# Two hybrid transformer layers with attention, SSD, PEER, mixer and FFN

A Trainium2 kernel in Tile, and a series of changes to it. Each change is traced through the code, then its result is given.

The kernel splits the F32 operands of most of its weight matmuls into a rounded `hi` part and a remainder `lo`, and `mm3` adds three products of these parts in PSUM; weights stream in by DMA through three-slot buffers, widened in some stages, and are split on `S`, `V` and `G`. In the PEER stage `u_blocks` computes 128 blocks of Gelu activations into the tiles `A`, and blocks not yet written serve as scratch for the scores `sc`, for `topk` and for the modulation generator `ada0`. The generators `topk`, `ada0` and `gates` are stepped between the blocks, so the order in which the code issues the steps and the blocks decides who uses a block first. The framework derives every semaphore from the reads and writes of each tile, and a pool gives each tag a fixed number of slots that are freed after a tile's last access. `norm_T` scales rows by a reciprocal root mean square and transposes them on `P` into `hi` and `lo` operands.

## The inputs

The reference program's inputs, by name, type and shape:

~~~text
x: float32 [1, 256, 1024]
norm1_g: float32 [1, 1024]
w_in: float32 [1, 1024, 11296]
q_norm_g: float32 [1, 64]
k_norm_g: float32 [1, 64]
conv_w: float32 [1, 4, 4096]
conv_b: float32 [1, 4096]
dt_bias: float32 [1, 32]
a_log: float32 [1, 32]
d_skip: float32 [1, 32]
ssd_norm_g: float32 [1, 2048]
w_attn_o: float32 [1, 1024, 1024]
w_ssd_o: float32 [1, 2048, 1024]
w_out: float32 [1, 1024, 1024]
norm2_g: float32 [1, 1024]
w_peer_q: float32 [1, 1024, 2048]
peer_keys1: float32 [1, 8, 128, 128]
peer_keys2: float32 [1, 8, 128, 128]
peer_u: float32 [1, 16384, 1024]
peer_v: float32 [1, 16384, 1024]
c_2: float32 [1, 1024]
ctx_2: float32 [1, 256, 1024]
c_ctx_2: float32 [1024]
ada_w_2: float32 [2, 1024, 6144]
ada_b_2: float32 [2, 6144]
norm_mix_w_2: float32 [2, 1024]
norm_ffn_w_2: float32 [2, 1024]
ev_w_in_2: float32 [1, 1024, 4096]
ev_w_out_2: float32 [1, 1024, 1024]
na_rpb_2: float32 [1, 8, 15, 31]
hg_lb_logits_2: float32 [2, 2, 512]
hg_norm_w_2: float32 [1, 512]
od_w_in_2: float32 [1, 1024, 3072]
od_conv_w_2: float32 [1, 3, 1024]
od_conv_b_2: float32 [1, 1024]
od_w_out_2: float32 [1, 1024, 1024]
ffn_w_up_2: float32 [2, 1024, 5632]
ffn_conv_w_2: float32 [2, 3, 2816]
ffn_conv_b_2: float32 [2, 2816]
ffn_w_down_2: float32 [2, 2816, 1024]
final_norm_w_2: float32 [1024]
~~~

## The kernel

This version passes the check below. Parts that the changes do not touch are left out, as marked.

~~~python
import itertools
from contextlib import ExitStack
import numpy as np
import concourse.bass as bass
from concourse import mybir
F32 = mybir.dt.float32
F32R = mybir.dt.float32r
BF = mybir.dt.bfloat16
I32 = mybir.dt.int32
U32 = mybir.dt.uint32
AF = mybir.ActivationFunctionType
OP = mybir.AluOpType
AX = mybir.AxisListType
D = 1024
T = 256
EPS = 1e-6
NEG = -1e30
FF = 2816
def constants():
    i = np.arange(128)
    t = np.arange(T)
    dist = np.concatenate([i[:, None] - t[None, :128], 128 + i[:, None] - t[None, :]], 1).astype(np.float32)
# ... lines 23 to 34 left out
    win = np.tile(win, (2, 1))
    rowmask = (i[:, None] // 32 == np.arange(4)[None, :]).astype(np.float32)
    sel = np.tile(np.eye(32, dtype=np.float32), (3, 1))
# ... lines 38 to 53 left out
def program(tc, I, out, C, taps=None, upto=99):
    nc = tc.nc
    taps = taps or {}
    V, S, G, P, Q = nc.vector, nc.scalar, nc.gpsimd, nc.tensor, nc.sync
    def tap(name, ap):
        if name in taps:
            Q.dma_start(taps[name], ap)
    top = ExitStack()
    cst = top.enter_context(tc.tile_pool(name="cst", bufs=1, reuse_waits="tile"))
    psp = top.enter_context(tc.tile_pool(name="psp", bufs=2, space=bass.MemoryType.PSUM))
    stream = top.enter_context(tc.tile_pool(name="stream", bufs=3, reuse_waits="tile"))
    keep = top.enter_context(tc.tile_pool(name="keep", bufs=1, reuse_waits="tile"))
    class _W:
        pool = None
        def tile(self, *a, **k):
            return self.pool.tile(*a, **k)
    wrk = _W()
    mm_tags = [("mm",), 0]
    def ps_mm(shape=(128, 256)):
        mm_tags[1] += 1
        tag = mm_tags[0][mm_tags[1] % len(mm_tags[0])]
        return psp.tile(list(shape), F32, name=tag, bufs=4 if tag == "acc" else 2)
    def ps_tr(shape):
        return psp.tile(list(shape), F32, name="tr", bufs=2)
    def ps_acc(shape=(128, 512)):
        return psp.tile(list(shape), F32, name="acc", bufs=4)
    x0 = I["x"].rearrange("b (n p) d -> p (b n) d", p=128)
    ident = cst.tile([128, 128], F32, name="ident")
# ... lines 82 to 100 left out
    cols = cst.tile([128, pos], F32, name="cols")
    def load_stage(i, eng):
        st = wrk.tile([128, 128], F32, name="t256", bufs=3)
# ... lines 104 to 112 left out
    def put_stage(i, st, n):
        pt = ps_tr((128, 128))
        P.transpose(pt[:, :n], st[:n, :], ident[:n, :n])
        V.tensor_copy(cols[:, starts[i]:starts[i] + n], pt[:, :n])
    def col(name, i=0, n=1):
        key, idx = name.rstrip("0123456789"), name[len(name.rstrip("0123456789")):]
        stride = {"cw": (32,), "ab": (48, 8), "nm": (8,), "nf": (8,), "fw": (66, 22), "fb": (22,), "ow": (8,),
                  "lb": (8,)}.get(key, ())
        if name in colpos:
            key, idx = name, ""
        p = colpos[key] + sum(int(d) * w for d, w in zip(idx, stride)) + i
        return cols[:, p:p + n]
    ones = cst.tile([128, 8], F32, name="ones")
    V.memset(ones, 1.0)
    csil = cst.tile([128, 2, 8], F32, name="csil")
    def prepare_cols():
        for w, nm_ in enumerate(("c", "cc")):
            S.activation(csil[:, w], col(nm_, 0, 8), AF.Tanh, scale=0.5)
            V.scalar_tensor_tensor(csil[:, w], csil[:, w], 1.0, col(nm_, 0, 8), op0=OP.add, op1=OP.mult)
            V.tensor_scalar(csil[:, w], csil[:, w], 0.5, None, op0=OP.mult)
        V.tensor_scalar(col("cw", 0, 128), col("cw", 0, 128), 0.5, None, op0=OP.mult)
        V.tensor_scalar(col("cb", 0, 32), col("cb", 0, 32), 0.5, None, op0=OP.mult)
    rowed = {slot: nc.dram_tensor(f"row_{slot}", (8, 128), F32, kind="Internal").ap()
             for slot in (0, 2, 3, 5, 6, 8, 9, 11, 12, "s0", "s1", "s2", "s3", "s4")}
    msc = cst.tile([128, 5, 8], F32, name="msc")
    mods = cst.tile([128, 14, 8], F32, name="mods")
    def ada(l, chunks, width, raws, accs, prods):
        rawc, prodc, accc = itertools.cycle(raws), itertools.cycle(prods), itertools.cycle(accs)
        for j, dests in chunks:
            acc_ = [next(accc) for _ in dests]
            for k in range(8):
                for o in range(0, D, width):
                    raw = next(rawc)
                    Q.dma_start(raw, I["ada_w_2"][l, k * 128:(k + 1) * 128, j * D + o:j * D + o + width])
                    for (slot, w), a in zip(dests, acc_):
                        a = a[:, o:o + width]
                        if k == 0:
                            S.activation(a, raw, AF.Copy, scale=csil[:, w, k:k + 1])
                        else:
                            t = next(prodc)
                            S.activation(t, raw, AF.Copy, scale=csil[:, w, k:k + 1])
                            G.tensor_tensor(a, a, t, op=OP.add)
                        yield
            yield
            for (slot, w), a in zip(dests, acc_):
                pt = ps_tr((128, 8))
                for c in range(8):
                    P.matmul(pt[:, c:c + 1], a[:, c * 128:c * 128 + 128], ones[:, 0:1], start=True, stop=True)
                V.tensor_tensor(mods[:, slot], pt, col(f"ab{l}{j}", 0, 8), op=OP.add)
            yield
            for slot, w in dests:
                to_row(slot, mods[:, slot])
    def to_row(slot, src):
        if slot in rowed:
            pt = ps_tr((8, 128))
            P.transpose(pt, src, ident)
            row8 = cst.tile([8, 128], F32, name="row8", bufs=2)
            V.tensor_copy(row8, pt)
            Q.dma_start(rowed[slot], row8)
    def row(dst, slot):
        Q.dma_start(dst, bass.AP(tensor=rowed[slot].tensor, offset=0, ap=[[0, 128], [1, D]]))
    def bcast_row(ap, n):
        return bass.AP(tensor=ap.tensor, offset=ap.offset, ap=[[0, 128], [1, n]])
    pool_every = [0, 0]
    after = []
    def held():
        st = ExitStack()
        for ins in after:
            st.enter_context(tc.issue_after(ins.ins))
        return st
    def split(raw, hi, lo, weights=False):
        S.activation(hi, raw, AF.Copy)
        eng = V
        if weights and pool_every[0]:
            pool_every[1] += 1
            eng = V if pool_every[1] % pool_every[0] else G
        eng.tensor_tensor(lo, raw, hi.bitcast(F32), op=OP.subtract)
    def mm3(ps, a, b, start, stop):
        ah, al = a
        bh, bl = b
        P.matmul(ps, ah, bh, start=start, stop=False)
        P.matmul(ps, ah, bl, start=False, stop=False)
        P.matmul(ps, al, bh, start=False, stop=stop)
    turns = {}
    def widen(pool=None, raw=0, parts=0):
        for kind, n in (("wraw", raw), ("whi", parts), ("wlo", parts)):
            turns[kind] = itertools.cycle([(pool, kind + "x", n)] * n + [(stream, kind, 3)] * 3)
    widen()
    def buf(kind):
        pool, name, n = next(turns[kind])
        return pool.tile([128, 1024], F32 if kind == "wraw" else F32R, name=name, bufs=n)
    def unit(dram):
        raw = buf("wraw")
        if len(dram.shape) == 3:
            raw = raw[:, :dram.shape[1] * dram.shape[2]].rearrange("p (k c) -> p k c", k=dram.shape[1])
        Q.dma_start(raw, dram)
        return raw
    def hilo():
        return buf("whi"), buf("wlo")
# ... lines 212 to 220 left out
    def load_dn(W, k0, gate=None, n=2, bufs=()):
        units = []
        for u in range(n):
            raw = unit(W[(k0 + u) * 128:(k0 + u + 1) * 128])
            hi, lo = bufs[u] if u < len(bufs) else hilo()
            with held():
                if gate is not None:
                    G.tensor_tensor(raw, raw, gate, op=OP.mult)
                split(raw, hi, lo, gate is None)
            units.append((hi, lo))
        return units
    def up_T(units, cg, h, ps, k0=0, nk=8, start=True, stop=True):
        for k in range(nk):
            hi, lo = units[k // 4]
            cs = slice(cg * 128, cg * 128 + 128)
            mm3(ps, (hi[:, k % 4, cs], lo[:, k % 4, cs]), (h[0][:, k0 + k], h[1][:, k0 + k]),
                start and k == 0, stop and k == nk - 1)
    def up_N(units, tt, h, ps):
        for k in range(8):
            hi, lo = units[k // 4]
            ts = slice(tt * 128, tt * 128 + 128)
            mm3(ps, (h[0][:, k, ts], h[1][:, k, ts]), (hi[:, k % 4], lo[:, k % 4]), k == 0, k == 7)
    def down(units, hk, acc, start, stop, free=False, tts=(0, 1)):
# ... lines 244 to 247 left out
        def emit():
            for tt, u, halves in steps:
                hi, lo = units[u]
                ts = slice(tt * 128, tt * 128 + 128)
                ah, al = hk[u][0][:, ts], hk[u][1][:, ts]
                st_, sp_ = start and u == 0, stop and u == n - 1
                for hf in halves:
                    fs = slice(hf * 512, hf * 512 + 512)
                    P.matmul(acc[tt][hf], ah, hi[:, fs], start=st_, stop=False, skip_group_check=free)
                    P.matmul(acc[tt][hf], ah, lo[:, fs], start=False, stop=False, skip_group_check=free)
                for hf in halves:
                    fs = slice(hf * 512, hf * 512 + 512)
                    P.matmul(acc[tt][hf], al, hi[:, fs], start=False, stop=sp_ and not free, skip_group_check=free)
        if stop:
            with tc.manual_schedule(engines={mybir.EngineType.PE}):
# ... lines 263 to 265 left out
    def start_acc(acc, x, stop=False):
        for tt in range(2):
            for hf in range(2):
                P.matmul(acc[tt][hf], ident, x[:, tt, hf * 512:hf * 512 + 512], start=True, stop=stop)
    def new_acc():
        return [[ps_acc() for _ in range(2)] for _ in range(2)]
    def rsqrt(v, mul, add):
        n = v.shape[-1]
        V.tensor_scalar(v, v, mul, add, op0=OP.mult, op1=OP.add)
        t = wrk.tile([128, 2, n], F32, name=f"rq{n}")
        y = wrk.tile([128, n], F32, name=f"ry{n}")
# ... lines 277 to 281 left out
            V.scalar_tensor_tensor(v if it == 2 else y, t[:, 1], 1.5, y, op0=OP.add, op1=OP.mult)
    def warm(src):
        S.activation(wrk.tile([128, 1], F32, name="warm"), src, AF.Sqrt, scale=0.0, bias=ones[:, 0:1])
    def rms_rstd(src, eps=EPS, also=None):
        ss = wrk.tile([128, 2], F32, name="ss", bufs=4)
        for hf in range(2):
            S.activation(wrk.tile([128, 512], BF, name="junk"), src(hf), AF.Square, accum_out=ss[:, hf:hf + 1])
            if also:
                also(hf)
        V.tensor_scalar(ss[:, 0:1], ss[:, 0:1], 1.0 / D, eps, op0=OP.mult, op1=OP.add)
        S.activation(ss[:, 1:2], ss[:, 1:2], AF.Sqrt, scale=1.0 / D, bias=ss[:, 0:1])
        V.reciprocal(ss[:, 1:2], ss[:, 1:2])
        return ss[:, 1:2]
    def norm_T(src, h, scale, shift=None, scr=None, eps=EPS):
        fs = [slice(0, 512), slice(512, 1024)]
        for tt in range(2):
            ts = slice(tt * 128, tt * 128 + 128)
            t = scr[tt] if scr else wrk.tile([128, D], F32, name="scr")
            rs = rms_rstd(lambda hf: src(tt, hf), eps, shift is not None and
                          (lambda hf: V.tensor_tensor(t[:, fs[hf]], src(tt, hf), scale[:, fs[hf]], op=OP.mult)))
            for hf in range(2):
                if shift is None:
                    V.scalar_tensor_tensor(t[:, fs[hf]], src(tt, hf), rs, scale[:, fs[hf]], op0=OP.mult, op1=OP.mult)
                else:
                    V.scalar_tensor_tensor(t[:, fs[hf]], t[:, fs[hf]], rs, shift[:, fs[hf]], op0=OP.mult, op1=OP.add)
            for hf in range(2):
                pt = ps_tr((128, 4, 128))
                for k in range(4):
                    P.transpose(pt[:, k], t[:, hf * 512 + k * 128:hf * 512 + k * 128 + 128], ident)
                ks = slice(4 * hf, 4 * hf + 4)
                last = [S.activation(h[0][:, ks, ts], pt, AF.Copy),
                        V.tensor_tensor(h[1][:, ks, ts], pt, h[0][:, ks, ts].bitcast(F32), op=OP.subtract)]
        after[:] = last
    def halves(x):
        return lambda tt, hf: x[:, tt, hf * 512:hf * 512 + 512]
    def nat_T(src, h, nchunk, scale=None):
        for c in range(nchunk):
            pt = ps_tr((128, 256))
            for tt in range(2):
                P.transpose(pt[:, tt * 128:tt * 128 + 128], src(tt, c), ident)
            if scale is None:
                S.activation(h[0][:, c], pt, AF.Copy)
                V.tensor_sub(h[1][:, c], pt, h[0][:, c].bitcast(F32))
            else:
                raw = wrk.tile([128, 256], F32, name="t256", bufs=3)
                S.activation(raw, pt, AF.Copy, scale=scale(c))
                V.tensor_copy(h[0][:, c], raw)
                V.tensor_sub(h[1][:, c], raw, h[0][:, c].bitcast(F32))
    def mix(main, side, per=1):
        for _ in main:
            for _ in range(per):
                next(side, None)
        for _ in side:
            pass
    b1 = ExitStack()
    late = b1.enter_context(tc.tile_pool(name="late1", bufs=1, reuse_waits="tile"))
    mem = b1.enter_context(tc.tile_pool(name="mem1", bufs=1, reuse_waits="tile"))
    wrk.pool = b1.enter_context(tc.tile_pool(name="wrk1", bufs=2, reuse_waits="tile"))
    widen(b1.enter_context(tc.tile_pool(name="str1", bufs=1, reuse_waits="tile")), 2, 1)
    Win = I["w_in"][0]
    x = mem.tile([128, 4, D], F32, name="xs")
# ... lines 343 to 349 left out
    h1 = (mem.tile([128, 8, T], F32R, name="h1h"), mem.tile([128, 8, T], F32R, name="h1l"))
# ... lines 351 to 353 left out
    alibi = mem.tile([128, 384], F32, name="alibi")
    G.dma_start(alibi, C["alibi"])
    causf = wrk.tile([128, 128], F32, name="t256", bufs=3)
    G.dma_start(causf, C["causal"])
    caus = mem.tile([128, 128], BF, name="caus")
    V.tensor_copy(caus, causf)
    dtw = late.tile([128, 4 * D], F32, name="xdt")
    tri = dtw[:, 0:128]
    V.tensor_scalar(tri, causf, 1.0, 0.0, op0=OP.add, op1=OP.max)
    identb = mem.tile([128, 128], BF, name="identb")
    V.tensor_copy(identb, ident)
    self_ = wrk.tile([96, 32], F32, name="t256", bufs=3)
    G.dma_start(self_, C["sel"])
    selb = mem.tile([96, 32], BF, name="selb")
    V.tensor_copy(selb, self_)
    dtb = mem.tile([32, 1], F32, name="dtb")
    G.dma_start(dtb, I["dt_bias"].rearrange("a h -> h a"))
    alog = mem.tile([128, 32], F32, name="alog")
    S.dma_start(alog, bcast_row(I["a_log"], 32))
    dsk = mem.tile([128, 32], F32, name="dsk")
    G.dma_start(dsk, bcast_row(I["d_skip"], 32))
    mm_tags[0] = ("mm", "mm", "acc")
    qkT = late.tile([128, 2, 8, T], F32, name="A16")
    vN = late.tile([128, 2, D], F32, name="B8")
    for which in range(2):
        qn = keep.tile([128, 2, D], F32, name="C8")
        r16 = wrk.tile([128, 2, 16], F32, name="r16")
        for pc in range(4):
            un = load_up(Win, which * D + pc * 256)
            for tt in range(2):
# ... lines 384 to 386 left out
                sq = wrk.tile([128, 256], F32, name="t256", bufs=3)
                S.activation(sq, ps, AF.Square)
                V.tensor_reduce(r16[:, tt, pc * 4:pc * 4 + 4], sq.rearrange("p (h d) -> p h d", d=64), axis=AX.X, op=OP.add)
        if which == 0:
            put_stage(0, *st1)
            put_stage(1, *st2)
            prepare_cols()
        rsqrt(r16.rearrange("p a b -> p (a b)"), 1.0 / 64, EPS)
        for tt in range(2):
            r3 = qn[:, tt].rearrange("p (h d) -> p h d", d=64)
            V.tensor_tensor(r3, r3, r16[:, tt].unsqueeze(2).to_broadcast([128, 16, 64]), op=OP.mult)
        for c in range(8):
# ... lines 399 to 403 left out
            else:
                S.activation(qkT[:, 1, c], pt, AF.Copy, scale=col("kn"))
    for pc in range(4):
        un = load_up(Win, 2 * D + pc * 256)
# ... lines 408 to 413 left out
    atn = keep.tile([128, 2, D], F32, name="C8")
    def attention():
        slopes = np.exp2(-8.0 * np.arange(1, 17, dtype=np.float32) / np.float32(16)).astype(np.float32)
        def weights(h):
            r = slice(64 * (h % 2), 64 * (h % 2) + 64)
            qh = qkT[r, 0, h // 2]
            kh = qkT[r, 1, h // 2]
            sc = ps_acc((128, 384))
            P.matmul(sc[:, 0:128], qh[:, 0:128], kh[:, 0:128], start=True, stop=True)
            P.matmul(sc[:, 128:384], qh[:, 128:256], kh, start=True, stop=True)
            s = wrk.tile([128, 384], F32, name="s")
            V.scalar_tensor_tensor(s, alibi, float(slopes[h]), sc, op0=OP.mult, op1=OP.add)
            nm = wrk.tile([128, 2], F32, name="nm")
            V.tensor_reduce(nm[:, 0:1], s[:, 0:128], axis=AX.X, op=OP.max, negate=True)
            V.tensor_reduce(nm[:, 1:2], s[:, 128:384], axis=AX.X, op=OP.max, negate=True)
            sm = wrk.tile([128, 2], F32, name="sm")
# ... lines 430 to 433 left out
        def values(h, s, sm):
# ... lines 435 to 437 left out
            pT = wrk.tile([128, 384], F32, name="pT")
# ... lines 439 to 454 left out
    bcT = mem.tile([128, 2, 8, T], F32, name="bcT")
    xs = mem.tile([128, 2, 2 * D], F32, name="xs")
    dtN = mem.tile([128, 2, 2, 32], F32, name="dtN")
    ac3 = mem.tile([96, T], BF, name="ac3")
    def dt_path():
# ... lines 460 to 501 left out
        b2 = wrk.tile([32, T], BF, name="db", bufs=1)
# ... lines 503 to 505 left out
    def conv_chunk(ps, ch):
        acc = wrk.tile([128, T], F32, name="cacc", bufs=3)
# ... lines 508 to 514 left out
    def conv_tail(ch, acc):
# ... lines 516 to 518 left out
        th = wrk.tile([128, T], F32, name="t256", bufs=3).rearrange("p (t c) -> p t c", t=2)
# ... lines 520 to 527 left out
    def flush():
        while later:
            conv_tail(*later.pop(0))
    def conv_piece(pc):
        un = load_up(Win, 5 * D + pc * 256)
        for cg in range(2):
# ... lines 534 to 537 left out
            if ch >= 16:
                th = wrk.tile([128, T], F32, name="t256", bufs=3)
# ... lines 540 to 543 left out
    gT = late.tile([128, 2, 8, T], F32, name="gT")
    def gate_piece(g, pc):
        un = load_up(Win, 9 * D + 32 + g * D + pc * 256)
        for cg in range(2):
            ps = ps_mm()
            up_T(un, cg, h1, ps)
            S.activation(gT[:, g, pc * 2 + cg], ps, AF.Tanh, scale=0.5)
# ... lines 551 to 559 left out
    xdt = late.tile([128, 2, 2 * D], F32, name="xdt")
# ... lines 561 to 573 left out
    zN = late.tile([128, 2, 2 * D], F32, name="A16")
    aT = (late.tile([128, 8, T], F32R, name="aTh"), late.tile([128, 8, T], F32R, name="B8"))
    mm_tags[0] = ("mm",)
    def decays(h, cbs):
# ... lines 578 to 583 left out
        m = wrk.tile([128, 384], F32, name="s")
# ... lines 585 to 588 left out
    def outputs(h, yo, m):
        hs = slice(h * 64, h * 64 + 64)
        os_ = slice((h % 8) * 64, (h % 8) * 64 + 64)
        P.matmul(yo[0][:, os_], m[:, 0:128], xdt[:, 0, hs], start=True, stop=True)
        P.matmul(yo[1][:, os_], m[:, 128:256], xdt[:, 0, hs], start=True, stop=False)
        P.matmul(yo[1][:, os_], m[:, 256:384], xdt[:, 1, hs], start=False, stop=True)
    def ssd_scan():
        yo = None
        for g in range(8):
# ... lines 598 to 604 left out
            cbs = wrk.tile([128, 384], F32, name="cbs")
# ... lines 606 to 617 left out
            if g % 2 == 1:
                fs = slice((g - 1) * 256, (g + 1) * 256)
                for tt in range(2):
                    V.tensor_tensor(xs[:, tt, fs], yo[tt], xs[:, tt, fs], op=OP.add)
                    V.tensor_tensor(xs[:, tt, fs], xs[:, tt, fs], zN[:, tt, fs], op=OP.mult)
                    ss = wrk.tile([128, 2], F32, name="ss2", bufs=4)
                    scr = wrk.tile([128, 256], F32, name="t256", bufs=3)
                    for j in range(2):
                        js = slice((g - 1 + j) * 256, (g + j) * 256)
                        S.activation(scr, xs[:, tt, js], AF.Square, accum_out=ss[:, j:j + 1])
                    rsqrt(ss, 1.0 / 256, 4 * EPS)
                    for j in range(2):
                        js = slice((g - 1 + j) * 256, (g + j) * 256)
                        V.tensor_scalar(xs[:, tt, js], xs[:, tt, js], ss[:, j:j + 1], None, op0=OP.mult)
    Wao, Wso = I["w_attn_o"][0], I["w_ssd_o"][0]
    def branch_a(pc):
        un = load_up(Wao, pc * 256)
        for cg in range(2):
            c = pc * 2 + cg
            ps = ps_mm()
            up_T(un, cg, aT, ps)
            V.scalar_tensor_tensor(gT[:, 0, c], gT[:, 0, c], 1.0, ps, op0=OP.add, op1=OP.mult)
    sc_ = ssd_scan()
    for i in range(8):
        z_piece(i)
        flush()
        if i > 1:
            next(sc_, None)
        conv_piece(i)
        if i > 1:
            next(sc_, None)
        if i == 0:
            nat_T(lambda tt, c: atn[:, tt, c * 128:(c + 1) * 128], aT, 8)
    for pc in range(4):
        branch_a(pc)
        flush()
        next(sc_, None)
    for _ in sc_:
        pass
    tap("xs", xs)
    tap("xdt", xdt)
# ... lines 659 to 661 left out
    yT = (late.tile([128, 16, T], F32R, name="xdt"), late.tile([128, 16, T], F32R, name="A16"))
    nat_T(lambda tt, c: xs[:, tt, c * 128:(c + 1) * 128], yT, 16, scale=lambda c: col("sg", c))
    mT = (late.tile([128, 8, T], F32R, name="aTh"), late.tile([128, 8, T], F32R, name="B8"))
    for pc in range(4):
# ... lines 666 to 677 left out
    x1d = nc.dram_tensor("x1_scratch", (2, 128, D), F32, kind="Internal").ap()
    x = keep.tile([128, 2, D], F32, name="C8")
# ... lines 680 to 684 left out
    extra = [mem.tile([128, 4, D], F32R, name=n) for n in ("xs", "bcT")]
# ... lines 686 to 690 left out
    def q_unit(c):
        raw = unit(Wq[:, c * 128:(c + 1) * 128].rearrange("(k p) c -> p k c", p=128)).rearrange("p k c -> p (k c)")
        hi, lo = hilo()
        with held():
            split(raw, hi, lo)
        return hi, lo
# ... lines 697 to 702 left out
    big = b2.enter_context(tc.tile_pool(name="big", bufs=1, reuse_waits="tile"))
    wrk.pool = b2.enter_context(tc.tile_pool(name="wrk2", bufs=2, reuse_waits="tile"))
    half0 = ExitStack()
    xh = (big.tile([128, 8, T], F32R, name="xnh"), big.tile([128, 8, T], F32R, name="xnl"))
    A = [half0.enter_context(tc.tile_pool(name="half0", bufs=1, side="right", reuse_waits="tile")), big]
    A = [A[i].tile([128, 64, T], F32, name=f"A{i}") for i in range(2)]
    blk = lambda b: A[b // 64][:, b % 64]
    flat = lambda b0, n: A[b0 // 64][:, b0 % 64:b0 % 64 + n].rearrange("p a b -> p (a b)")
    sc = flat(64, 16).rearrange("p (t c k) -> p t c k", t=2, c=16)
    kT = flat(103, 8).rearrange("p (c k) -> p c k", c=16)
    eqs = itertools.cycle([flat(84, 4), flat(80, 4)])
    for s_, nm in enumerate(("peer_keys1", "peer_keys2")):
        G.dma_start(kT[:, s_::2], I[nm])
    norm_T(lambda tt, hf: acc[tt][hf], xh, nrow, scr=(x[:, 0], x[:, 1]), eps=4 * EPS)
    x = flat(80, 8).rearrange("p (t d) -> p t d", t=2)
    with held():
        for tt in range(2):
            S.activation(x[:, tt, 0:512], acc[tt][0], AF.Copy, scale=0.5)
            V.tensor_scalar(x[:, tt, 512:1024], acc[tt][1], 0.5, None, op0=OP.mult)
            Q.dma_start(x1d[tt], x[:, tt])
    tap("x1", x)
    for c in range(16):
# ... lines 725 to 732 left out
        for tt in range(2):
            P.matmul(pt[:, tt * 128:tt * 128 + 128], qc[:, tt * 128:tt * 128 + 128], kT[:, c], start=True, stop=True)
        V.tensor_copy(sc[:, :, c], pt.rearrange("p (t k) -> p t k", t=2))
    tap("sc", sc)
    wk = keep.tile([128, 4 * D], BF, name="C8")
    iT = wk[:, 0:1280].rearrange("p (j t) -> p j t", j=5)
    iox = wk[:, 1280:2304].rearrange("p (i t) -> p i t", t=8)
    eqw = wk[:, 2304:2816].rearrange("p (i t) -> p i t", t=8)
    oas = itertools.cycle([wk[:, 2816:3840].rearrange("p (i t) -> p i t", t=8),
                           wrk.tile([128, 128, 8], BF, name="oa", bufs=1)])
    iota = wk[:, 3840:4096].bitcast(F32)
    G.dma_start(iota, C["iota"])
    V.tensor_copy(iox, iota.unsqueeze(2).to_broadcast([128, 128, 8]))
    def topk():
        for tt in range(2):
            rg = flat(88 + 4 * tt, 4)
            v = rg[:, 0:256].rearrange("p (c k) -> p c k", c=16)
            ix = rg[:, 256:512].bitcast(U32).rearrange("p (c k) -> p c k", c=16)
            sv = rg[:, 512:640].rearrange("p (h k) -> p h k", h=8)
            px = rg[:, 640:768].bitcast(U32).rearrange("p (h k) -> p h k", h=8)
            s2 = flat(96, 1)[:, 0:128]
            cand = flat(97, 1)
            for h in range(8):
                for half in range(2):
                    c = 2 * h + half
                    s1 = sc[:, tt, c]
                    V.max(v[:, c, 0:8], s1)
                    V.max_index(ix[:, c, 0:8], v[:, c, 0:8], s1)
                    V.match_replace(s2, v[:, c, 0:8], s1, -3e38)
                    V.max(v[:, c, 8:16], s2)
                    V.max_index(ix[:, c, 8:16], v[:, c, 8:16], s2)
                yield
                V.tensor_tensor(cand.rearrange("p (a b) -> p a b", a=16),
                                v[:, 2 * h].unsqueeze(2).to_broadcast([128, 16, 16]),
                                v[:, 2 * h + 1].unsqueeze(1).to_broadcast([128, 16, 16]), op=OP.add)
                V.max(sv[:, h, 0:8], cand)
                V.max_index(px[:, h, 0:8], sv[:, h, 0:8], cand)
                V.match_replace(cand, sv[:, h, 0:8], cand, -3e38)
                V.max(sv[:, h, 8:16], cand)
                V.max_index(px[:, h, 8:16], sv[:, h, 8:16], cand)
                yield
            fx = rg[:, 768:1024].rearrange("p (c k) -> p c k", c=16)
            V.tensor_copy(fx, ix)
            ab = flat(98, 1).rearrange("p (s h k) -> p s h k", s=2, h=8)
            t0 = flat(99, 1).rearrange("p (s h k) -> p s h k", s=2, h=8)
            pxi = flat(100, 1).bitcast(U32).rearrange("p (s h k) -> p s h k", s=2, h=8)
            V.tensor_scalar(pxi[:, 0], px, 4, None, op0=OP.logical_shift_right)
            V.tensor_scalar(pxi[:, 1], px, 15, None, op0=OP.bitwise_and)
            V.tensor_copy(ab, pxi)
            sel = flat(99, 1).rearrange("p (s c) -> p s c", s=2)
            for s_ in range(2):
                for hs in (slice(0, 4), slice(4, 8)):
                    eq = next(eqs).rearrange("p (h k a) -> p h k a", h=4, k=16)
                    V.tensor_tensor(eq, ab[:, s_, hs].unsqueeze(3).to_broadcast([128, 4, 16, 16]),
                                    iota[:, 0:16].unsqueeze(1).unsqueeze(1).to_broadcast([128, 4, 16, 16]),
                                    op=OP.is_equal)
                    yield
                    V.tensor_tensor(eq, eq, fx[:, s_::2][:, hs].unsqueeze(2).to_broadcast([128, 4, 16, 16]), op=OP.mult)
                    yield
                    V.tensor_reduce(sel[:, s_].rearrange("p (h k) -> p h k", h=8)[:, hs], eq, axis=AX.X, op=OP.add)
                    yield
            gw = flat(101, 1)[:, 0:128].rearrange("p (h k) -> p h k", h=8)
            V.tensor_tensor(gw, sv, sv[:, :, 0:1].to_broadcast([128, 8, 16]), op=OP.subtract)
            S.activation(gw, gw, AF.Exp)
            r8 = flat(101, 1)[:, 128:136]
            V.tensor_reduce(r8, gw, axis=AX.X, op=OP.add)
            V.reciprocal(r8, r8)
            V.tensor_tensor(gw, gw, r8.unsqueeze(2).to_broadcast([128, 8, 16]), op=OP.mult)
            pt = ps_tr((128, 384))
            for j, src in enumerate((sel[:, 0], sel[:, 1], gw.rearrange("p h k -> p (h k)"))):
                P.transpose(pt[:, j * 128:j * 128 + 128], src, ident)
            ts = slice(tt * 128, tt * 128 + 128)
            V.tensor_copy(iT[:, 0:3, ts], pt.rearrange("p (j t) -> p j t", j=3))
            rest = flat(102, 1)[:, 0:128]
            V.tensor_tensor(rest, pt[:, 256:384], iT[:, 2, ts], op=OP.subtract)
            V.tensor_copy(iT[:, 3, ts], rest)
            V.tensor_tensor(iT[:, 4, ts], rest, iT[:, 3, ts], op=OP.subtract)
            yield
    def gates(half):
        hs = slice(half * 64, half * 64 + 64)
        for t0 in range(0, T, 8):
            ts = slice(t0, t0 + 8)
            oa, eq = next(oas), eqw
            V.tensor_tensor(oa, iox, iT[:, 1, ts].unsqueeze(1).to_broadcast([128, 128, 8]), op=OP.is_equal)
            V.tensor_tensor(eq, iox[:, hs], iT[:, 0, ts].unsqueeze(1).to_broadcast([128, 64, 8]), op=OP.is_equal)
            ob = wrk.tile([128, 3, 64, 8], BF, name="ob")
            for j in range(3):
                V.tensor_tensor(ob[:, j], eq, iT[:, 2 + j, ts].unsqueeze(1).to_broadcast([128, 64, 8]), op=OP.mult)
            pg = ps_tr((128, 8, 64))
            for t in range(8):
                for j in range(3):
                    P.matmul(pg[:, t], oa[:, :, t], ob[:, j, :, t], start=j == 0, stop=j == 2)
            dst = A[half][:, :, ts]
            V.tensor_tensor(dst, dst, pg.rearrange("p t b -> p b t"), op=OP.mult)
            yield
    Ut, Vt = I["peer_u"], I["peer_v"][0]
    POOL_U = set(range(5, 76, 4)) | set(range(80, 128, 5))
    POOL_V = set(range(1, 64, 2))
    def u_split(b):
        raw = unit(Ut[b * 128:(b + 1) * 128])
        hi, lo = hilo()
        S.activation(hi, raw, AF.Copy)
        (G if b in POOL_U else V).tensor_tensor(lo, raw, hi.bitcast(F32), op=OP.subtract)
        return hi, lo
    def u_blocks(b0, b1_):
        for b in range(b0, b1_):
            hi, lo = ut.pop(b)
            if b < 126:
                ut[b + 2] = u_split(b + 2)
            ps = ps_mm()
            for k in range(8):
                ks = slice(k * 128, k * 128 + 128)
                mm3(ps, (hi[:, ks], lo[:, ks]), (xh[0][:, k], xh[1][:, k]), k == 0, k == 7)
            S.activation(blk(b), ps, AF.Gelu)
            yield
    last_hi = [None]
    def v_split(b):
        raw = unit(Vt[b * 128:(b + 1) * 128])
        hi, lo = hilo()
        last_hi[0] = S.activation(hi, raw, AF.Copy)
        (G if b in POOL_V else V).tensor_tensor(lo, raw, hi.bitcast(F32), op=OP.subtract)
        return hi, lo
    def v_blocks(b0, b1_):
        for b in range(b0, b1_):
# ... lines 857 to 859 left out
            wh = wrk.tile([128, T], F32R, name="wwh", bufs=2)
            wl = wrk.tile([128, T], F32R, name="wwl", bufs=2)
# ... lines 862 to 864 left out
    def both(*gens):
        live = [iter(g) for g, _ in gens]
        cnt = [0.0] * len(gens)
        while live:
            for i, (g, rate) in enumerate(gens):
                cnt[i] += rate
                while cnt[i] >= 1:
                    cnt[i] -= 1
                    next(g, None)
            yield
    ut, vt = {b: u_split(b) for b in range(2)}, {}
    ar = flat(112, 16)
    more = flat(108, 4).rearrange("p (n c) -> p n c", n=2)
    ada0 = ada(0, [(0, [(0, 0), (12, 1)]), (1, [(1, 0), (13, 1)])] + [(j, [(j, 0)]) for j in range(2, 6)], 512,
               [ar[:, 2048:2560], ar[:, 2560:3072], more[:, 0], more[:, 1]], [ar[:, 0:1024], ar[:, 1024:2048]],
               [ar[:, 3072:3584], ar[:, 3584:4096]])
    ADA, TOPK = 140, 58
    def even(gen, i, n, blocks):
        for _ in range((i + 1) * n // blocks - i * n // blocks):
            next(gen, None)
    tk = topk()
    for i, _ in enumerate(u_blocks(0, 76)):
        even(tk, i, TOPK, 73)
        even(ada0, i, ADA, 103)
    for _ in tk:
        pass
    tap("iT", iT)
    g0 = gates(0)
    for i, _ in enumerate(u_blocks(76, 128)):
        even(g0, i, 32, 50)
        even(ada0, i + 76, ADA, 103)
        if i + 76 == 105:
            for _ in ada0:
                pass
    for _ in g0:
        pass
    xx = [unit(x1d[tt]) for tt in range(2)]
    vt[0] = v_split(0)
# ... lines 903 to 906 left out
    at, pt_ = big.tile([128, 2, D], F32, name="xnh"), big.tile([128, 2, D], F32, name="xnl")
    ada1 = ada(1, [(j, [(6 + j, 0)]) for j in range(6)], D, [pt_[:, 0], pt_[:, 1]], [at[:, 0]], [at[:, 1]])
    g1 = gates(1)
    for i, _ in enumerate(v_blocks(0, 64)):
        if i % 2:
            next(g1, None)
        if i % 5 in (1, 3):
            next(ada1, None)
    half0.close()
    def scales(i, slot, w):
        V.scalar_tensor_tensor(msc[:, i], mods[:, slot], 1.0, col(w, 0, 8), op0=OP.add, op1=OP.mult)
        to_row(f"s{i}", msc[:, i])
    st = ExitStack()
    early = st.enter_context(tc.tile_pool(name="early", bufs=1, side="right", reuse_waits="tile"))
    F = early.tile([128, 2, 2, 2, 2, T], F32, name="F")
    Ff = F.rearrange("p a b c d t -> p (a b c d t)").rearrange("p (n d) -> p n d", d=D)
    cx = early.tile([128, 2, D], F32, name="n8")
    Q.dma_start(cx, I["ctx_2"].rearrange("b (n p) d -> p (b n) d", p=128))
    hc = (early.tile([128, 8, T], F32R, name="hch"), early.tile([128, 8, T], F32R, name="hcl"))
# ... lines 926 to 933 left out
    lbc = cst.tile([128, 3, 8], F32, name="lbc")
# ... lines 935 to 944 left out
    for i, _ in enumerate(v_blocks(64, 128)):
        if i % 5 in (1, 3):
            next(ada1, None)
        if i in (4, 6, 8):
            scales(*((0, 1, "nm0"), (1, 4, "nf0"), (4, 13, "nm0"))[i // 2 - 2])
# ... lines 950 to 955 left out
    for _ in ada1:
        pass
    scales(2, 7, "nm1")
    scales(3, 10, "nf1")
    b2.close()
    b3 = ExitStack()
    class Pools:
        def __init__(self, st, first=None, theirs="", **names):
            self.pools = {k: st.enter_context(tc.tile_pool(name=k, bufs=1, reuse_waits="tile")) for k in names}
            self.names = {n: k for k, ns in names.items() for n in ns.split()}
            self.pools[""] = first
            self.names.update((n, "") for n in theirs.split())
        def tile(self, shape, dt, name):
            return self.pools[self.names.get(name, "mem")].tile(shape, dt, name=name)
    def conv3(dst, src, wn, bn, ch):
        first = S.activation(dst, src, AF.Identity, scale=col(wn + "1", ch), bias=col(bn, ch))
        V.scalar_tensor_tensor(dst[:, 1:], src[:, :T - 1], col(wn + "0", ch), dst[:, 1:], op0=OP.mult, op1=OP.add)
        V.scalar_tensor_tensor(dst[:, :T - 1], src[:, 1:], col(wn + "2", ch), dst[:, :T - 1], op0=OP.mult, op1=OP.add)
        return first
    def hid_tiles():
        return (wrk.tile([128, T], F32R, name="hdh", bufs=6), wrk.tile([128, T], F32R, name="hdl", bufs=6))
    class Units:
        def __init__(self, *loads):
            self.loads, self.got = loads, {}
        def __getitem__(self, i):
            if i not in self.got:
                self.got[i] = self.loads[i]()
            return self.got[i]
    def dn_buf():
        return tuple(wrk.tile([128, D], F32R, name=n, bufs=4) for n in ("dnh", "dnl"))
    class Stage:
        def __init__(self, n, ups, down_, slots):
            self.n, self.ups, self.down_, self.slots = n, ups, down_, slots
            self.units = self.load(0)
        def load(self, g):
            W, cs = self.ups
            return Units(*[lambda c=c: load_up(W, c + g * 256) for c in cs],
                         lambda: load_dn(self.down_, 2 * g, self.grow, 2, [dn_buf() for _ in range(2)]))
        def rows(self):
            r = wrk.tile([128, 2, D], F32, name="rows", bufs=1)
            row(r[:, 0], self.slots[0])
            row(r[:, 1], self.slots[1])
            self.grow = wrk.tile([128, D], F32, name="grow")
            row(self.grow, self.slots[2])
            self.r = r
        def run(self, after_=None):
            h = (mem.tile([128, 8, T], F32R, name="hh"), mem.tile([128, 8, T], F32R, name="hl"))
            norm_T(lambda tt, hf: acc[tt][hf], h, self.r[:, 0], self.r[:, 1])
            last = None
            for g in range(self.n):
                hids = []
                for cg in range(2):
                    hd = hid_tiles()
                    a = self.make(self.units, h, cg, 2 * g + cg)
                    if g == 0 and cg == 0:
                        after[:] = [self.mark]
                    split(a, hd[0], hd[1])
                    hids.append(hd)
                new = self.units[len(self.ups[1])], hids
                if 0 < g < self.n - 1:
                    down(*last, acc, False, False, True)
                elif after_ and g == 0:
                    after_.rows()
                last = new if g < self.n - 1 else (last[0] + new[0], last[1] + new[1])
# ... lines 1020 to 1025 left out
    class Ffn(Stage):
        def __init__(self, l, slots):
            self.l = l
            super().__init__(FF // 256, (I["ffn_w_up_2"][l], (0, FF)), I["ffn_w_down_2"][l], slots)
        def make(self, un, h, cg, ch):
            ps = ps_mm()
            up_T(un[0], cg, h, ps)
            a = wrk.tile([128, T], F32, name="ca", bufs=3)
# ... lines 1034 to 1039 left out
    class Mixer(Stage):
        def __init__(self, slots):
            super().__init__(4, (I["od_w_in_2"][0], (D, 2 * D, 0)), I["od_w_out_2"][0], slots)
        def make(self, un, h, cg, ch):
            ps = ps_mm()
            up_T(un[0], cg, h, ps)
            c = wrk.tile([128, T], F32, name="cc", bufs=3)
# ... lines 1047 to 1050 left out
            a = wrk.tile([128, T], F32, name="ca", bufs=3)
# ... lines 1052 to 1058 left out
    wrk.pool = st.enter_context(tc.tile_pool(name="wrk4", bufs=2, reuse_waits="tile"))
    widen(st.enter_context(tc.tile_pool(name="str4", bufs=1, reuse_waits="tile")), 1, 1)
    h = (mem.tile([128, 8, T], F32R, name="hh"), mem.tile([128, 8, T], F32R, name="hl"))
    first.append(load_up(Wev, 768))
    cnak = mem.tile([128, 4, T], F32, name="cnak")
    def first_T(pc, hsrc, dst):
        for u in range(2):
            ps = ps_mm()
            up_T(first[pc], u, hsrc, ps)
            S.activation(dst[:, pc * 2 + u], ps, AF.Copy)
    first_T(0, hc, cnak)
    norm_T(lambda tt, hf: acc[tt][hf], h, Ff[:, 2], Ff[:, 3], scr=(Ff[:, 0], Ff[:, 1]))
    x = keep.tile([128, 2, D], F32, name="C8")
# ... lines 1072 to 1076 left out
    def mt(shape, name, dt=F32):
        return mem.tile(list(shape), dt, name=name)
# ... lines 1079 to 1094 left out
    grow = mem.tile([128, D], F32, name="grow")
# ... lines 1096 to 1107 left out
    mixn = mem.tile([128, 2, D], F32, name="n8")
    def copy_T(dst, scale=1.0):
        def put(ps, i):
            S.activation(dst[:, i], ps, AF.Copy, scale=scale)
        return put
    def gate_T(d, which):
        def put(ps, i):
            o = F[:, d, i // 2, which, i % 2]
            S.activation(o, ps, AF.Tanh, scale=0.5)
            j = d * 4 + i
            V.tensor_scalar(o, o, lbc[:, 2, j:j + 1], lbc[:, 1, j:j + 1], op0=OP.mult, op1=OP.add)
        return put
    def silu(o, ps):
        S.activation(o, ps, AF.Tanh, scale=0.5)
        V.scalar_tensor_tensor(o, o, 1.0, ps, op0=OP.add, op1=OP.mult)
# ... lines 1123 to 1135 left out
    def copy_N(dst):
        return lambda ps, tt, cs: S.activation(dst[:, tt, cs], ps, AF.Copy)
    def gate_N(ps, tt, cs):
        silu(gN[:, tt, cs], ps)
        G.tensor_tensor(gN[:, tt, cs], gN[:, tt, cs], nw[:, cs], op=OP.mult)
    def nattn():
        base = I["na_rpb_2"]
        def load_bias(hd):
            raw = wrk.tile([128, 2, 256], F32, name="braw", bufs=1)
# ... lines 1145 to 1150 left out
            bias = wrk.tile([128, 2, 256], F32, name="bias")
# ... lines 1152 to 1155 left out
        def weights(hd, tt, bias):
# ... lines 1157 to 1161 left out
            s = wrk.tile([128, 512], F32, name="s")
            V.tensor_tensor(s[:, 0:256], sc_[:, 0:256], bias[:, tt], op=OP.add)
            S.activation(s[:, 256:512], sc_[:, 256:512], AF.Copy)
            nm = wrk.tile([128, 1], F32, name="nm")
            V.tensor_reduce(nm, s, axis=AX.X, op=OP.max, negate=True)
            sm = wrk.tile([128, 1], F32, name="sm")
# ... lines 1168 to 1170 left out
        def values(hd, tt, s, sm):
# ... lines 1172 to 1175 left out
            pT = wrk.tile([128, 512], F32, name="pT")
# ... lines 1177 to 1193 left out
    LF, KD = {}, {}
    def logs(d):
        LF[d] = mem.tile([128, 2, 2, 2, T], F32, name=("lf", "hch")[d])
        S.activation(LF[d].rearrange("p a b c t -> p (a b c t)"), F[:, d].rearrange("p a b c t -> p (a b c t)"), AF.Ln,
                     scale=-1.0, bias=1.0)
    flat3 = lambda t: t.rearrange("p a b c -> p (a b c)")
    def decay(d, pc):
# ... lines 1201 to 1205 left out
        e = wrk.tile([128, 2, 2, T], F32, name="e", bufs=1)
# ... lines 1207 to 1242 left out
    def queries(d, pc):
        V.tensor_tensor(LF[d][:, pc, 1], LF[d][:, pc, 1], hq[:, 2 * pc:2 * pc + 2], op=OP.mult)
    def hgrn(mixH):
        def states(hd, d):
# ... lines 1247 to 1256 left out
            et = wrk.tile([128, 512], F32, name="et")
            S.activation(et.rearrange("p (v n) -> p v n", n=8), tots[d][pc][:, hh].unsqueeze(1).to_broadcast([128, 64, 8]),
                         AF.Exp)
            for vh in range(2):
# ... lines 1261 to 1270 left out
                sv = wrk.tile([128, 512], F32, name="sv", bufs=3)
# ... lines 1272 to 1275 left out
        def by_chunk(hd):
            ivm[hd] = []
            for tt, name in enumerate(("s", "pT")):
                t = wrk.tile([128, 512], F32, name=name).rearrange("p (v n) -> p v n", n=4)
                G.tensor_tensor(t, iv[:, tt, hd * 128:hd * 128 + 128].unsqueeze(2).to_broadcast([128, 128, 4]),
                                rmask.unsqueeze(1).to_broadcast([128, 128, 4]), op=OP.mult)
                ivm[hd].append(t)
        def outputs(hd, d, at_, st_, qe):
# ... lines 1284 to 1297 left out
            ss = wrk.tile([128, 2], F32, name="ss4")
            scr = wrk.tile([128, 512], BF, name="junk")
# ... lines 1300 to 1358 left out
    def out_att(tt):
        acc[tt] = [ps_acc(), ps_acc()]
        for hf in range(2):
            P.matmul(acc[tt][hf], ident, x[:, tt, hf * 512:hf * 512 + 512], start=True, stop=True)
        for u in range(4):
            down(ua[u:u + 1], [(mixA[0][:, u], mixA[1][:, u])], acc, False, False, True, (tt,))
            yield
# ... lines 1366 to 1384 left out
    wrk.pool = st.enter_context(tc.tile_pool(name="wrk5", bufs=2, reuse_waits="tile"))
    widen(st.enter_context(tc.tile_pool(name="str5", bufs=1, reuse_waits="tile")), 3, 5)
    fw = mem.tile([128, D], F32, name="fw")
# ... lines 1388 to 1392 left out
    for tt in range(2):
        scr = wrk.tile([128, D], F32, name="scr")
# ... lines 1395 to 1402 left out
def kernel(**inputs):
# ... lines 1404 to 1408 left out
    for group, prefix, aps in ((inputs, "in_", I), (constants(), "const_", C)):
        for name, a in group.items():
            a = lay_out(name, a)
            arrays[prefix + name] = a
            aps[name] = nc.dram_tensor(prefix + name, a.shape, mybir.dt.from_np(a.dtype), kind="ExternalInput").ap()
    out = nc.dram_tensor("out_0", (1, T, D), F32, kind="ExternalOutput").ap()
# ... lines 1415 to 1419 left out
~~~

## The check

Each version is built for the chip and then run in the instruction-level simulator with its race detector on. The run must end, and the outputs must be finite and agree with the reference within bounds. A version can fail by a data race (a PSUM bank conflict among them), a semaphore race, a deadlock, NaN or inf, wrong values, a read of memory that it has not written, or a refusal by the build. The simulator fills memory that was never written with NaN and refuses most reads of bytes that still belong to an earlier tile. Tile gives a tile its slot at its first write; tiles of one tag take their slots in the order in which the code first writes them, while other ready work may be reordered; a deadlock over slots is found when the kernel is built.

## Change 1, to the kernel above

~~~diff
--- before.py
+++ after.py
@@ -803,7 +803,7 @@
                 P.transpose(pt[:, j * 128:j * 128 + 128], src, ident)
             ts = slice(tt * 128, tt * 128 + 128)
             V.tensor_copy(iT[:, 0:3, ts], pt.rearrange("p (j t) -> p j t", j=3))
-            rest = flat(102, 1)[:, 0:128]
+            rest = flat(78, 1)[:, 0:128]
             V.tensor_tensor(rest, pt[:, 256:384], iT[:, 2, ts], op=OP.subtract)
             V.tensor_copy(iT[:, 3, ts], rest)
             V.tensor_tensor(iT[:, 4, ts], rest, iT[:, 3, ts], op=OP.subtract)
~~~

The change moves the scratch `rest` in `topk` from block 102 to block 78 of the `A` tiles. Two things are to be checked: whether no score in `sc` that a later pass of `topk` reads lies in block 78 when `rest` is written, and whether the last read of `rest` comes before `u_blocks` writes `blk(78)`.

`sc` is `flat(64, 16)` with two token halves, 16 rows and 128 keys, so a half takes 2048 columns, or eight blocks of 256. `sc[:, 0]` fills blocks 64–71 and `sc[:, 1]` fills blocks 72–79; block 78 holds `sc[:, 1, 12]` in columns 0–127 and `sc[:, 1, 13]` behind it. `rest` is now `flat(78, 1)[:, 0:128]`, the very bytes of `sc[:, 1, 12]`.

The pass with `tt` = 0 writes `rest` in its last step, step 29 of 58. The pass with `tt` = 1 reads `s1 = sc[:, tt, c]` for `h` = 6, `half` = 0 in step 42. The accesses are ordered, so no race arises: `V.max` and `V.max_index` simply rank rounding residues of gate weights in place of scores.

`blk(78)` belongs to `u_blocks(76, 128)`, which follows `for _ in tk:`, so `rest` has been read into `iT[:, 4, ts]` by then and that place holds. Head 6 nevertheless selects wrong experts for tokens 128–255, and the output there is wrong.

Verdict: it gives wrong values.

Result: the version gave wrong values.

~~~text
output 0 (1, 256, 1024): relative error 1.872e-01 (under 2e-2 is asked for); farthest at (0, 186, 172): 37.79794692993164 for 7.924630641937256
~~~

## Change 2, to the kernel above

~~~diff
--- before.py
+++ after.py
@@ -826,7 +826,7 @@
             V.tensor_tensor(dst, dst, pg.rearrange("p t b -> p b t"), op=OP.mult)
             yield
     Ut, Vt = I["peer_u"], I["peer_v"][0]
-    POOL_U = set(range(5, 76, 4)) | set(range(80, 128, 5))
+    POOL_U = set(range(4, 76, 2)) | set(range(77, 128, 3))
     POOL_V = set(range(1, 64, 2))
     def u_split(b):
         raw = unit(Ut[b * 128:(b + 1) * 128])
@@ -884,7 +884,7 @@
             next(gen, None)
     tk = topk()
     for i, _ in enumerate(u_blocks(0, 76)):
-        even(tk, i, TOPK, 73)
+        even(tk, i, TOPK, 74)
         even(ada0, i, ADA, 103)
     for _ in tk:
         pass
~~~

The change gives `G` more of the `lo` subtractions in `u_split` and spreads the steps of `topk` over 74 blocks, not 73. Two things are to be checked: whether `topk` has read each part of `sc` before `u_blocks` writes the same block from 64 to 75, and whether the `wlo` buffers filled on `G` are complete before `mm3` reads them and free before reuse.

One pass of `topk` yields 16 times over the heads, 12 times in the `eq` loops and once at its end, so two passes make 58 steps. The last read of `sc` is `s1` at `tt` = 1, `h` = 7, in step 29 + 15 = 44. After block `i` the loop has issued `(i + 1) * 58 // 74` steps: 43 after block 55, 44 after block 56. `blk(64)`, the first block of `sc`, is written eight blocks later, and each write from there on waits for the earlier reads of its block. The scratch in blocks 80–102 is finished by step 58, issued after block 73.

`u_split(b + 2)` stands before the matmuls of block `b`, so three `lo` tiles live together, and `stream` gives `wlo` three slots. The slot for `b + 2` comes from block `b - 1`, whose `mm3` calls stand earlier.

`G` reads `raw` and `hi`, both in SBUF, and the Trainium skill's GPSIMD Engine Reference has its ordinary elementwise path compute in fp32. `mm3` reads `lo` behind a semaphore derived from that write, whichever engine made it. Both places hold.

Verdict: it passes the check.

Result: the version passed the check.

## Change 3, to the kernel above

~~~diff
--- before.py
+++ after.py
@@ -884,16 +884,16 @@
             next(gen, None)
     tk = topk()
     for i, _ in enumerate(u_blocks(0, 76)):
-        even(tk, i, TOPK, 73)
-        even(ada0, i, ADA, 103)
+        even(tk, i, TOPK, 74)
+        even(ada0, i, ADA, 108)
     for _ in tk:
         pass
     tap("iT", iT)
     g0 = gates(0)
     for i, _ in enumerate(u_blocks(76, 128)):
         even(g0, i, 32, 50)
-        even(ada0, i + 76, ADA, 103)
-        if i + 76 == 105:
+        even(ada0, i + 76, ADA, 108)
+        if i + 76 == 109:
             for _ in ada0:
                 pass
     for _ in g0:
~~~

The change spreads `topk` over 74 blocks and `ada0` over 108, and drains `ada0` after block 109 rather than 105. Two things are to be checked: whether `topk` has read each part of `sc` before `u_blocks` writes over it, and whether the last use of `more` and `ar` by `ada0` comes before `u_blocks` writes `blk(108)` and the blocks after it.

`topk` has 2 × 29 = 58 steps, and its last read of `sc`, row pair `h` = 7 of `tt` = 1, is in step 44. `57 * 58 // 74` is 44, so this step is issued after block 56. `sc` starts at block 64, so every block of it is read before `u_blocks` writes there. The other scratch, up to block 102, is done at step 58, after block 73.

`ada0` has two chunks of 32 + 2 steps and four of 16 + 2, which makes 140. Its 96 raw loads rotate over four buffers, and the last one lands in `more[:, 1]` and is read in step 138. Step 140 holds the last matmuls on an accumulator in `ar`. The pacing issues `(i + 1) * 140 // 108` steps: 138 after block 106 and exactly 140 after block 107.

`blk(108)` comes next, and `blk(112)`, the first block of `ar`, four blocks after that. What remains after step 140 is `to_row`, which reads `mods` and touches neither buffer; it is issued after block 108. Each overwrite therefore follows the last read in code order, and the tracked dependency holds it back.

Verdict: it passes the check.

Result: the version passed the check.

## Change 4, to the kernel above

~~~diff
--- before.py
+++ after.py
@@ -826,7 +826,7 @@
             V.tensor_tensor(dst, dst, pg.rearrange("p t b -> p b t"), op=OP.mult)
             yield
     Ut, Vt = I["peer_u"], I["peer_v"][0]
-    POOL_U = set(range(5, 76, 4)) | set(range(80, 128, 5))
+    POOL_U = set(range(4, 76, 2)) | set(range(77, 128, 3))
     POOL_V = set(range(1, 64, 2))
     def u_split(b):
         raw = unit(Ut[b * 128:(b + 1) * 128])
@@ -874,9 +874,10 @@
             yield
     ut, vt = {b: u_split(b) for b in range(2)}, {}
     ar = flat(112, 16)
-    more = flat(108, 4).rearrange("p (n c) -> p n c", n=2)
+    more = [wrk.tile([128, 3, 64, 8], BF, name="ob").rearrange("p a b c -> p (a b c)")[:, 0:1024].bitcast(F32)
+            for _ in range(2)]
     ada0 = ada(0, [(0, [(0, 0), (12, 1)]), (1, [(1, 0), (13, 1)])] + [(j, [(j, 0)]) for j in range(2, 6)], 512,
-               [ar[:, 2048:2560], ar[:, 2560:3072], more[:, 0], more[:, 1]], [ar[:, 0:1024], ar[:, 1024:2048]],
+               [ar[:, 2048:2560], ar[:, 2560:3072]] + more, [ar[:, 0:1024], ar[:, 1024:2048]],
                [ar[:, 3072:3584], ar[:, 3584:4096]])
     ADA, TOPK = 140, 58
     def even(gen, i, n, blocks):
~~~

The change gives `G` more `u_split` subtractions and moves the two `more` buffers of `ada0` from blocks 108–111 into two `ob` tiles. Two things are to be checked: whether each `more` view holds one 512-column F32 `raw`, and whether `ada0` can reach its last read of `more` without waiting on `gates(0)`, whose `ob` and `tr` tiles share its tags.

An `ob` tile has 3 × 64 × 8 = 1536 BF columns; the first 1024, bitcast, give 512 F32 columns, one `raw` at width 512. The view fits.

`wrk2` has two `ob` slots, and `more` holds both until steps 137 and 138 of the 140 in `ada0`. `even(g0, i, 32, 50)` issues the first step of `gates(0)` after block 77, so its `ob` must wait, and with it `pg`. `tr` tiles are first written in code order, so every `tr` tile of `ada0` issued later waits as well.

After block 76 `ada0` has issued `77 * 140 // 103` = 104 steps, and step 104 is the matmul of chunk 3 into its `tr` tile. The accumulators alternate: chunk 4 overwrites the one read by chunk 2's matmuls in step 86, chunk 5 the one read in step 104. Both stand ahead of `pg`. The remaining raw reads thus need no later `tr` tile; they finish, both slots come free and `gates(0)`, which needs only blocks 0–63 of `A`, goes on. The extra `G` subtractions touch SBUF tiles only.

Verdict: it passes the check.

Result: the version passed the check.

## Change 5, on top of change 4

~~~diff
--- before.py
+++ after.py
@@ -708,9 +708,9 @@
     A = [A[i].tile([128, 64, T], F32, name=f"A{i}") for i in range(2)]
     blk = lambda b: A[b // 64][:, b % 64]
     flat = lambda b0, n: A[b0 // 64][:, b0 % 64:b0 % 64 + n].rearrange("p a b -> p (a b)")
-    sc = flat(64, 16).rearrange("p (t c k) -> p t c k", t=2, c=16)
-    kT = flat(103, 8).rearrange("p (c k) -> p c k", c=16)
-    eqs = itertools.cycle([flat(84, 4), flat(80, 4)])
+    sc = flat(112, 16).rearrange("p (t c k) -> p t c k", t=2, c=16)
+    kT = flat(104, 8).rearrange("p (c k) -> p c k", c=16)
+    eqs = [flat(88, 8), flat(80, 8)]
     for s_, nm in enumerate(("peer_keys1", "peer_keys2")):
         G.dma_start(kT[:, s_::2], I[nm])
     norm_T(lambda tt, hf: acc[tt][hf], xh, nrow, scr=(x[:, 0], x[:, 1]), eps=4 * EPS)
@@ -745,13 +745,13 @@
     V.tensor_copy(iox, iota.unsqueeze(2).to_broadcast([128, 128, 8]))
     def topk():
         for tt in range(2):
-            rg = flat(88 + 4 * tt, 4)
+            rg = flat(64 + 4 * tt, 4)
             v = rg[:, 0:256].rearrange("p (c k) -> p c k", c=16)
             ix = rg[:, 256:512].bitcast(U32).rearrange("p (c k) -> p c k", c=16)
             sv = rg[:, 512:640].rearrange("p (h k) -> p h k", h=8)
             px = rg[:, 640:768].bitcast(U32).rearrange("p (h k) -> p h k", h=8)
-            s2 = flat(96, 1)[:, 0:128]
-            cand = flat(97, 1)
+            s2 = flat(72, 1)[:, 0:128]
+            cand = flat(73, 1)
             for h in range(8):
                 for half in range(2):
                     c = 2 * h + half
@@ -773,16 +773,16 @@
                 yield
             fx = rg[:, 768:1024].rearrange("p (c k) -> p c k", c=16)
             V.tensor_copy(fx, ix)
-            ab = flat(98, 1).rearrange("p (s h k) -> p s h k", s=2, h=8)
-            t0 = flat(99, 1).rearrange("p (s h k) -> p s h k", s=2, h=8)
-            pxi = flat(100, 1).bitcast(U32).rearrange("p (s h k) -> p s h k", s=2, h=8)
+            ab = flat(74, 1).rearrange("p (s h k) -> p s h k", s=2, h=8)
+            t0 = flat(75, 1).rearrange("p (s h k) -> p s h k", s=2, h=8)
+            pxi = flat(76, 1).bitcast(U32).rearrange("p (s h k) -> p s h k", s=2, h=8)
             V.tensor_scalar(pxi[:, 0], px, 4, None, op0=OP.logical_shift_right)
             V.tensor_scalar(pxi[:, 1], px, 15, None, op0=OP.bitwise_and)
             V.tensor_copy(ab, pxi)
-            sel = flat(99, 1).rearrange("p (s c) -> p s c", s=2)
+            sel = flat(75, 1).rearrange("p (s c) -> p s c", s=2)
             for s_ in range(2):
                 for hs in (slice(0, 4), slice(4, 8)):
-                    eq = next(eqs).rearrange("p (h k a) -> p h k a", h=4, k=16)
+                    eq = eqs[s_].rearrange("p (h k a) -> p h k a", h=8, k=16)[:, hs]
                     V.tensor_tensor(eq, ab[:, s_, hs].unsqueeze(3).to_broadcast([128, 4, 16, 16]),
                                     iota[:, 0:16].unsqueeze(1).unsqueeze(1).to_broadcast([128, 4, 16, 16]),
                                     op=OP.is_equal)
@@ -791,10 +791,10 @@
                     yield
                     V.tensor_reduce(sel[:, s_].rearrange("p (h k) -> p h k", h=8)[:, hs], eq, axis=AX.X, op=OP.add)
                     yield
-            gw = flat(101, 1)[:, 0:128].rearrange("p (h k) -> p h k", h=8)
+            gw = flat(77, 1)[:, 0:128].rearrange("p (h k) -> p h k", h=8)
             V.tensor_tensor(gw, sv, sv[:, :, 0:1].to_broadcast([128, 8, 16]), op=OP.subtract)
             S.activation(gw, gw, AF.Exp)
-            r8 = flat(101, 1)[:, 128:136]
+            r8 = flat(77, 1)[:, 128:136]
             V.tensor_reduce(r8, gw, axis=AX.X, op=OP.add)
             V.reciprocal(r8, r8)
             V.tensor_tensor(gw, gw, r8.unsqueeze(2).to_broadcast([128, 8, 16]), op=OP.mult)
@@ -803,7 +803,7 @@
                 P.transpose(pt[:, j * 128:j * 128 + 128], src, ident)
             ts = slice(tt * 128, tt * 128 + 128)
             V.tensor_copy(iT[:, 0:3, ts], pt.rearrange("p (j t) -> p j t", j=3))
-            rest = flat(102, 1)[:, 0:128]
+            rest = flat(78, 1)[:, 0:128]
             V.tensor_tensor(rest, pt[:, 256:384], iT[:, 2, ts], op=OP.subtract)
             V.tensor_copy(iT[:, 3, ts], rest)
             V.tensor_tensor(iT[:, 4, ts], rest, iT[:, 3, ts], op=OP.subtract)
@@ -826,7 +826,7 @@
             V.tensor_tensor(dst, dst, pg.rearrange("p t b -> p b t"), op=OP.mult)
             yield
     Ut, Vt = I["peer_u"], I["peer_v"][0]
-    POOL_U = set(range(4, 76, 2)) | set(range(77, 128, 3))
+    POOL_U = set(range(77, 128, 2))
     POOL_V = set(range(1, 64, 2))
     def u_split(b):
         raw = unit(Ut[b * 128:(b + 1) * 128])
@@ -873,30 +873,26 @@
                     next(g, None)
             yield
     ut, vt = {b: u_split(b) for b in range(2)}, {}
-    ar = flat(112, 16)
+    ar = flat(96, 16)
     more = [wrk.tile([128, 3, 64, 8], BF, name="ob").rearrange("p a b c -> p (a b c)")[:, 0:1024].bitcast(F32)
             for _ in range(2)]
     ada0 = ada(0, [(0, [(0, 0), (12, 1)]), (1, [(1, 0), (13, 1)])] + [(j, [(j, 0)]) for j in range(2, 6)], 512,
                [ar[:, 2048:2560], ar[:, 2560:3072]] + more, [ar[:, 0:1024], ar[:, 1024:2048]],
                [ar[:, 3072:3584], ar[:, 3584:4096]])
-    ADA, TOPK = 140, 58
-    def even(gen, i, n, blocks):
-        for _ in range((i + 1) * n // blocks - i * n // blocks):
-            next(gen, None)
     tk = topk()
+    ADA = 140
     for i, _ in enumerate(u_blocks(0, 76)):
-        even(tk, i, TOPK, 73)
-        even(ada0, i, ADA, 103)
-    for _ in tk:
-        pass
+        next(tk, None)
+        for _ in range((i + 1) * ADA // 74 - i * ADA // 74):
+            next(ada0, None)
+    for g in (tk, ada0):
+        for _ in g:
+            pass
     tap("iT", iT)
     g0 = gates(0)
     for i, _ in enumerate(u_blocks(76, 128)):
-        even(g0, i, 32, 50)
-        even(ada0, i + 76, ADA, 103)
-        if i + 76 == 105:
-            for _ in ada0:
-                pass
+        if i * 32 // 50 > (i - 1) * 32 // 50:
+            next(g0, None)
     for _ in g0:
         pass
     xx = [unit(x1d[tt]) for tt in range(2)]
~~~

The change lays out `sc`, `kT`, `eqs`, `ar` and the scratch of `topk` anew, finishes `topk` and `ada0` before block 76, and alters `POOL_U`. Two things are to be checked: whether the last use of blocks 64–78 by `topk` comes before `u_blocks` writes `blk(64)`, and whether the score matmuls have read `kT` before `ada0` writes `ar` over it.

`topk` has 2 × (16 + 12 + 1) = 58 steps, and the first loop runs one per block, so step 58 is issued after block 57. It holds the last reads of the scratch: `sel` in block 75 and `gw` in 77 by the transposes, `rest` in 78 by the final subtraction. `blk(64)` is issued after six more whole blocks, and each write from there on waits for the earlier reads of its block. `eqs` (80–95) and `sc` (112–127) lie in blocks that `u_blocks` reaches only after both generators are drained.

`kT` takes 16 × 128 = 2048 columns, blocks 104–111, and `ar` takes 96–111, so its raw and product buffers from column 2048 lie on `kT`. The loop `for c in range(16):` issues every matmul on `kT[:, c]` before `ada0` exists, and the first DMA into `ar[:, 2048:2560]` is issued after block 0. Both access the tile `A1`, so the DMA waits for the matmuls.

All 140 steps of `ada0` are issued by block 73 and the rest before block 76. `ar` is read out before `blk(96)`, and `more` gives back its `ob` slots ahead of `gates(0)`.

Verdict: it passes the check.

Result: the version passed the check.

## Change 6, on top of change 5

~~~diff
--- before.py
+++ after.py
@@ -708,8 +708,8 @@
     A = [A[i].tile([128, 64, T], F32, name=f"A{i}") for i in range(2)]
     blk = lambda b: A[b // 64][:, b % 64]
     flat = lambda b0, n: A[b0 // 64][:, b0 % 64:b0 % 64 + n].rearrange("p a b -> p (a b)")
-    sc = flat(112, 16).rearrange("p (t c k) -> p t c k", t=2, c=16)
-    kT = flat(104, 8).rearrange("p (c k) -> p c k", c=16)
+    sc = flat(96, 16).rearrange("p (t c k) -> p t c k", t=2, c=16)
+    kT = flat(88, 8).rearrange("p (c k) -> p c k", c=16)
     eqs = [flat(88, 8), flat(80, 8)]
     for s_, nm in enumerate(("peer_keys1", "peer_keys2")):
         G.dma_start(kT[:, s_::2], I[nm])
@@ -826,7 +826,7 @@
             V.tensor_tensor(dst, dst, pg.rearrange("p t b -> p b t"), op=OP.mult)
             yield
     Ut, Vt = I["peer_u"], I["peer_v"][0]
-    POOL_U = set(range(77, 128, 2))
+    POOL_U = set(range(4, 76, 2)) | set(range(77, 128, 3))
     POOL_V = set(range(1, 64, 2))
     def u_split(b):
         raw = unit(Ut[b * 128:(b + 1) * 128])
@@ -873,26 +873,30 @@
                     next(g, None)
             yield
     ut, vt = {b: u_split(b) for b in range(2)}, {}
-    ar = flat(96, 16)
+    ar = flat(112, 16)
     more = [wrk.tile([128, 3, 64, 8], BF, name="ob").rearrange("p a b c -> p (a b c)")[:, 0:1024].bitcast(F32)
             for _ in range(2)]
     ada0 = ada(0, [(0, [(0, 0), (12, 1)]), (1, [(1, 0), (13, 1)])] + [(j, [(j, 0)]) for j in range(2, 6)], 512,
                [ar[:, 2048:2560], ar[:, 2560:3072]] + more, [ar[:, 0:1024], ar[:, 1024:2048]],
                [ar[:, 3072:3584], ar[:, 3584:4096]])
+    ADA, TOPK = 140, 58
+    def even(gen, i, n, blocks):
+        for _ in range((i + 1) * n // blocks - i * n // blocks):
+            next(gen, None)
     tk = topk()
-    ADA = 140
     for i, _ in enumerate(u_blocks(0, 76)):
-        next(tk, None)
-        for _ in range((i + 1) * ADA // 74 - i * ADA // 74):
-            next(ada0, None)
-    for g in (tk, ada0):
-        for _ in g:
-            pass
+        even(tk, i, TOPK, 74)
+        even(ada0, i, ADA, 108)
+    for _ in tk:
+        pass
     tap("iT", iT)
     g0 = gates(0)
     for i, _ in enumerate(u_blocks(76, 128)):
-        if i * 32 // 50 > (i - 1) * 32 // 50:
-            next(g0, None)
+        even(g0, i, 32, 50)
+        even(ada0, i + 76, ADA, 108)
+        if i + 76 == 109:
+            for _ in ada0:
+                pass
     for _ in g0:
         pass
     xx = [unit(x1d[tt]) for tt in range(2)]
~~~

The change moves `sc`, `kT` and `ar`, alters `POOL_U`, and paces `topk` over 74 blocks and `ada0` over 108. Two things are to be checked: whether `topk` has read `sv` and `fx` before `u_blocks` writes their blocks, and whether `ada0` can reach its last read of `more` without a `tr` tile that follows a `gates(0)` tile waiting for an `ob` slot.

For `tt` = 1, `rg` is blocks 68–71, with `sv` in block 70 and `fx` in block 71. `sv` is last read for `gw` in step 58, issued after block 73; `fx` in step 56, issued after block 71. `blk(70)` and `blk(71)` are written when `70 * 58 // 74` = 54 and 55 steps are out, so Gelu values replace both too soon. This would spoil the gates, but scheduling comes before any run.

`more` holds both `ob` slots until steps 137 and 138 of `ada0`. `gates(0)` issues its first step after block 77, when `ada0` stands at `77 * 140 // 108` = 99. Chunk 3's matmuls, step 104, are issued only after block 80, so their `tr` tile comes after three `pg` tiles.

The circle closes. The first `ob` of `gates(0)` needs a slot from `more`. `more` needs chunk 5's reads. Chunk 5 first overwrites accumulator `ar[:, 1024:2048]`, which must wait for chunk 3's matmuls. Their `tr` tile must follow the first `pg`, and `pg` needs that `ob`. With two slots and none free, the build stops at the `ob` multiplies.

Verdict: it deadlocks.

Result: the version deadlocked.

~~~text
DeadlockException: Deadlock detected!
Tile xnl_12236 (needed by I-12313, InstDMACopy from kernel.py::146) is waiting for a slot of tag 'xnl' (without tag= or offset=, a tile's tag is its name) of pool 'big' (bufs=1); all of that tag's slots are held by xnl_5710.
Tile ob_9466 (needed by I-9467, InstTensorTensor from kernel.py::820) is waiting for a slot of tag 'ob' (without tag= or offset=, a tile's tag is its name) of pool 'wrk2' (bufs=2); all of that tag's slots are held by ob_6352, ob_6353.
Tile mm_11531 (needed by I-11532, InstMatmult from kernel.py::193) is waiting for a slot of tag 'mm' (without tag= or offset=, a tile's tag is its name) of pool 'psp' (bufs=2); all of that tag's slots are held by mm_11435, mm_11467.
[cut]
~~~
